# A change to a kernel

A Trainium2 kernel in raw Bass. Each change is traced through the code before it is run; then its result is given, and at the end why.

## The inputs

From the reference program:

~~~python
D_MODEL = 1024
BATCH = 1
SEQ = 256
DEPTH = 2
HEAD_DIM = 64
A_HEADS = 4
IDX_HEADS = 8
IDX_DIM = 64
DSA_TOPK_MAX = 256
DSA_IDX_SCALE = (IDX_HEADS ** -0.5) * (IDX_DIM ** -0.5)
B_HEADS = 4
MOBA_BLOCK = 256
MOBA_TOPK = 3
MOBA_Q_CHUNK = 64
C_HEADS = 8
Q_BLOCK = 128
D_FF = 2816
ROPE_THETA = 10000.0
RMS_EPS = 1e-6
A_WIDTH = A_HEADS * HEAD_DIM
B_WIDTH = B_HEADS * HEAD_DIM
C_WIDTH = C_HEADS * HEAD_DIM
MIX_WIDTH = A_WIDTH + B_WIDTH + C_WIDTH
IN_SIZES = (A_WIDTH, HEAD_DIM, HEAD_DIM, IDX_HEADS * IDX_DIM, IDX_DIM, IDX_HEADS,
            B_WIDTH, B_WIDTH, B_WIDTH,
            C_WIDTH, C_WIDTH, C_WIDTH, C_HEADS, C_WIDTH)
IN_WIDTH = sum(IN_SIZES)
CTX_LEN = 256
GRID_W = 64
N_EVEN = (DEPTH + 1) // 2
N_ODD = DEPTH // 2
EPS = 1e-6
ML_HEADS = 4
ML_DQK = 128
ML_DV = 128
ML_CHUNK = 64
ML_QK_W = ML_HEADS * ML_DQK
ML_W = ML_HEADS * ML_DV
ML_GATES = 4 * ML_HEADS
GLA_HEADS = 4
GLA_DK = 64
GLA_DV = 128
GLA_LR = 16
GLA_TAU = 16.0
GLA_CHUNK = 32
RW_HEAD = 64
def setup_inputs(seed=0):
    out = dict(first_inputs(seed))
    for name, value in second_inputs(seed + 1).items():
        if name != "x":
            out[name + "_2"] = value
    return out
def setup_inputs(seed=0):
    import zlib
    import numpy as np
    out = dict(_drawn_inputs(seed))
    spreads = {}
    factors = {'a_q_norm': 5.354,
     'a_k_norm': 4.771,
     'b_q_norm': 5.813,
     'b_k_norm': 6.247,
     'c_q_norm': 5.351,
     'c_k_norm': 4.983,
     'norm_g_2': 3.111,
     'ffn_conv_b_2': 8.0,
     'ev_conv_b_2': 200.0,
     'ev_gla_b_2': 5.902,
     'ev_head_g_2': 113.06,
     'rw_w1_2': 176.774,
     'rw_w2_2': 172.854,
     'rw_a0_2': 5.859,
     'rw_a1_2': 5.848,
     'rw_a2_2': 5.867,
     'rw_w0_2': 3.816}
    for name, (base, spread) in spreads.items():
        noise = np.random.default_rng([zlib.crc32(name.encode()), seed]).standard_normal(out[name].shape)
        drawn = base * np.exp(spread * noise) if base else spread * noise
        out[name] = jnp.asarray(drawn.astype(out[name].dtype))
    for name, factor in factors.items():
        out[name] = (out[name] * factor).astype(out[name].dtype)
    return out
~~~

## The kernel

This version passes the check below. Parts that the changes do not touch are left out, as marked.

~~~python
from contextlib import ExitStack
from collections import namedtuple
import numpy as np
import concourse.bass as bass
from concourse import mybir
F32 = mybir.dt.float32
F32R = mybir.dt.float32r
ALU = mybir.AluOpType
ACT = mybir.ActivationFunctionType
AX = mybir.AxisListType
E05 = float(np.exp(np.float64(-0.5)))
WS = 2048
# ... lines 13 to 42 left out
        self.eng, self.step, self.steps, self.before = eng, step, 0, None
# ... lines 44 to 54 left out
class Vector(Line):
# ... lines 56 to 58 left out
    def tsc(self, o, a, s1, s2, op0, op1, then=None):
        self.turn()
        if op1 is None:
            self.done(self.eng.tensor_scalar(o, a, s1, None, op0), then)
        else:
            self.done(self.eng.tensor_scalar(o, a, s1, s2, op0, op1), then)
    def stt(self, o, a, s, b, op0, op1, then=None):
        self.turn()
        self.done(self.eng.scalar_tensor_tensor(out=o, in0=a, scalar=s, in1=b, op0=op0, op1=op1), then)
# ... lines 68 to 75 left out
        self.done(self.eng.tensor_reduce(o, i, AX.X, ALU.max, negate=True), then)
# ... lines 77 to 79 left out
    def fill(self, o, v, then=None):
        self.turn()
        self.done(self.eng.memset(o, v), then)
# ... lines 83 to 92 left out
    def act(self, o, i, f, then=None, bias=0.0, scale=1.0, total=None):
        self.turn()
        if total is None:
            self.done(self.eng.activation(o, i, f, bias=bias, scale=scale), then)
        else:
            self.done(self.eng.activation(o, i, f, bias=bias, scale=scale, accum_out=total), then)
    def copy(self, o, i, then=None, scale=1.0):
        self.turn()
        self.done(self.eng.activation(o, i, ACT.Copy, scale=scale), then)
# ... lines 102 to 107 left out
        self.eng, self.taken = eng, [()] * 8
    def bank(self, b, *taken_by):
        for tick in self.taken[b]:
            self.eng.wait_ge(*tick)
        self.taken[b] = taken_by
# ... lines 113 to 116 left out
    def tr(self, o, i, ident, then=None):
# ... lines 118 to 198 left out
def program(nc, dr, out):
    ctx = ExitStack()
    with ctx:
# ... lines 202 to 205 left out
        def signal(name, keys):
            return Signal(sem(name), keys)
# ... lines 208 to 211 left out
        def bank(i):
            return psum[:, i, :]
# ... lines 214 to 244 left out
        ident = C("ident")
# ... lines 246 to 249 left out
        def xh(cols):
            return x_high[:, 0:8 * cols].rearrange("p (k t) -> p k t", k=8)
        def xl(cols):
            return x_low[:, 0:8 * cols].rearrange("p (k t) -> p k t", k=8)
# ... lines 254 to 286 left out
        stored = sem("stored")
        act_step, dve_step, pool_step = sem("act_step"), sem("dve_step"), sem("pool_step")
# ... lines 289 to 306 left out
        def mms(T, specs, then=None):
            for n, (o, l, r, a, z) in enumerate(specs):
                T.mm(o, l, r, a, z, then if n == len(specs) - 1 else None)
        def trs(T, specs, then=None):
            for n, (o, i) in enumerate(specs):
                T.tr(o, i, ident, then if n == len(specs) - 1 else None)
        FFN1 = [("f", i) for i in range(4)]
        NORMS = [("f", 0), ("m", 0), ("f", 1), ("f", 2), ("m", 1), ("f", 3), ("e", 1), ("e", 0), ("c", 4, 1),
# ... lines 315 to 329 stand in the diff
        GATES = [("e", 1), ("e", 0), ("c", 4, 1), ("c", 4, 0), ("r", 0), ("c", 5, 0)]
        md_ok = signal("md_ok", [(l, i) for l in range(2) for i in range(2)])
        def src_of(q):
            if q[0] == "f":
                g = P("ng")[:, ((q[1] % 2) * 2 + q[1] // 2) * 8:((q[1] % 2) * 2 + q[1] // 2) * 8 + 8]
                return h, (lambda k: g[:, k:k + 1]), None, 0, 256
            if q[0] == "m":
                g = P("ng")[:, (4 + q[1]) * 8:(4 + q[1]) * 8 + 8]
                return h, (lambda k: g[:, k:k + 1]), None, 0, 256
            l = 0 if q in (("e", 0), ("e", 1), ("c", 4, 0), ("c", 4, 1)) else 1
            part, w = (1 if q[0] == "c" else 0), q[-1]
            both = q != ("c", 5, 0)
            return ((hc if w else h), (lambda k: mD[:, 2 * part, k, w:w + 1]),
# ... lines 343 to 349 stand in the diff
                o = 14108 if q[0] == "c" else 13312
                x = arena[:, o:o + 3072]
# ... lines 352 to 357 stand in the diff
        XT = wide[:, 25856:29952].rearrange("p (k t) -> p k t", k=8)
        x_whole = wide[:, 8192:10240].rearrange("p (k t) -> p k t", k=8)
        ntmp = sb("ntmp", [128, 256])
        nbuf = sb("nbuf", [128, 48])
        nsm = [nbuf[:, 24 * i:24 * i + 24] for i in range(2)]
        def nsmall(q):
            return nsm[NORMS.index(q) % 2]
# ... lines 365 to 371 left out
        def rows_ready(q, n, t):
# ... lines 373 to 379 stand in the diff
            src = src_of(q)[0]
            sm = nsmall(q)
            for t in range(2):
                A.eng.wait_ge(*rows_ready(q, n, t))
                A.act(scratch_of(q)[1], src[:, t, 512 * n:512 * n + 512], ACT.Square, sq_ok(q) if n and t else None,
                      scale=1.0 / 32, total=sm[:, 2 * n + t:2 * n + t + 1])
        def norm_root(A, q):
            sm = nsmall(q)
            A.eng.wait_ge(*ms_ok[q])
            A.act(sm[:, 16:18], sm[:, 16:18], ACT.Sqrt, rs_ok(q))
        def norm_act(A, q):
            src, scale, shift, c0, cols = src_of(q)
            se = A.eng
            if q not in RAW + CONV:
                A.act(nsmall(q)[:, 20:21], ident[:, 0:1], ACT.Sqrt)
                for n in range(2):
                    norm_squares(A, q, n)
                norm_root(A, q)
            if q == FFN1[0]:
                split_act(A, ("gu", 0, 0))
                se.wait_ge(ld_prm, 16)
# ... lines 401 to 407 stand in the diff
                if shift is None:
                    A.act(o, p, ACT.Identity, xh_ok((q, k)), scale=scale(k))
                else:
                    A.act(o, p, ACT.Identity, xh_ok((q, k)), scale=scale(k), bias=shift(k))
                if q in SHARED and k % 2 == 0:
                    A.act(whole_of(q, k), p, ACT.Identity, xw_ok((q, k)), scale=scale(k), bias=shift(k))
# ... lines 414 to 419 left out
        def norm_factors(D, q):
            ve = D.eng
            sm = nsmall(q)
            ve.wait_ge(*sq_ok[q])
            D.stt(sm[:, 8:10], sm[:, 0:2], 1e-6, sm[:, 2:4], ALU.add, ALU.add)
            D.recip(sm[:, 16:18], sm[:, 8:10], ms_ok(q))
            ve.wait_ge(*rs_ok[q])
            if q[-1] == 0 and q == ("e", 0):
# ... lines 428 to 438 stand in the diff
            if q not in CONV:
                norm_factors(D, q)
# ... lines 441 to 443 left out
            for k in range(8):
                ve.wait_ge(*xh_ok[q, k])
                hi = xh(cols)[:, k, c0:c0 + 256].bitcast(F32)
                lo = xl(cols)[:, k, c0:c0 + 256]
                p = bank(norm_bank(q, k))[:, 0:256]
                if q in SHARED and k % 2 == 0:
                    ve.wait_ge(*xw_ok[q, k])
                    D.tt(lo, whole_of(q, k), hi, ALU.subtract, xl_ok((q, k)))
# ... lines 452 to 458 stand in the diff
                key = LAST[q]
# ... lines 460 to 465 left out
        def norm_pe(T, q):
            te = T.eng
# ... lines 468 to 474 stand in the diff
                    T.mm(bank(b)[:, 128 * t:128 * t + 128], src[:, t, 128 * k:128 * k + 128], scratch_of(q)[0][:, t, :],
                         True, True, xt_mm((q, k)) if t else None)
# ... lines 477 to 491 left out
        IMG = arena[:, 11264:12056].rearrange("p (i r c) -> p i r c", i=2, r=6)
        IMC = arena[:, 12056:12572].rearrange("p (i c) -> p i c", i=2)
        ACC = arena[:, 12572:14108].rearrange("p (i t) -> p i t", i=3)
        CPROD = arena[:, 17180:18204].rearrange("p (a t) -> p a t", a=4)
        CY = arena[:, 11264:15360].rearrange("p (b n) -> p b n", n=1024)
# ... lines 497 to 511 left out
        def y_done(i, n, tb):
            if i < 4:
                return h_ok[("f", i), n, tb]
            return yd_ok[i, n, tb] if tb % 2 else ya_ok[i, n, tb]
        def ffn_pe(T, i):
            te = T.eng
            tok = 512 if i == 4 else 256
            norms = norms_of(i)
            for q in norms:
                norm_pe(T, q)
            x_hi, x_lo = xh(tok), xl(tok)
            for f in range(22):
# ... lines 524 to 526 left out
                for half in range(2):
                    b = 2 * (f % 3) + half
                    T.bank(b, prod_ok[i, f] if half else (silu_ok[i, f] if i < 4 else img_ok[i, f]))
                    for k in range(8):
                        if f == 0 and half == 0:
                            for q in norms:
                                te.wait_ge(*xl_ok[q, k])
                        o = 1024 * half + 128 * k
                        if not wt:
                            T.mm(bank(b)[:, 0:tok], raw(key)[:, o:o + 128], x_whole[:, k, :], k == 0, k == 7,
                                 None if k < 7 else w_free(key) if half else gate_mm((i, f)))
                            continue
                        mms(T, products(bank(b)[:, 0:tok], [y[:, o:o + 128] for y in wt],
                                        [x_hi[:, k, :], x_lo[:, k, :]], k == 0, k == 7),
                            None if k < 7 else w_free(key) if half else gate_mm((i, f)))
# ... lines 542 to 548 left out
            for n in range(2):
                for g in range(6):
# ... lines 551 to 557 left out
                    for tb in tbs:
# ... lines 559 to 561 left out
                        for k in range(chunks(g)):
                            c = slice(128 * tb, 128 * tb + 128)
# ... lines 564 to 586 left out
                        mod_turn_pe(T, 1, 11)
        def ffn_act(A, i):
# ... lines 589 to 599 stand in the diff
                bg = bank(2 * (f % 3))
                se.wait_ge(*gate_mm[i, f])
# ... lines 602 to 605 left out
                else:
                    if f >= 2:
                        se.wait_ge(*conv_ok[i, f - 2])
                    else:
                        se.wait_ge(*cleared[i])
                    if i == 4:
                        A.copy(IMC[:, f % 2, 1:257], bg[:, 0:256])
                    A.copy(IMG[:, f % 2, 1:5, 1:65], bg[:, lat0:lat0 + 256].rearrange("p (r c) -> p r c", r=4),
# ... lines 614 to 630 left out
            for n in range(2):
                for g in range(6):
# ... lines 633 to 646 left out
                    if n and g == 1:
                        for q in GATED[i]:
                            gate_squares(A, q, 0)
                    if i == 4 and (n, g) == (0, 1):
                        mod_act(A, 1, 11)
                if i >= 4:
# ... lines 653 to 662 stand in the diff
            A.eng.wait_ge(*conv_ok[i, f])
            a = ACC[:, f % 3, 0:512 if i == 4 else 256]
# ... lines 665 to 682 left out
        def conv_taps(D, i, f):
            l, lat0 = i - 4, 256 if i == 4 else 0
            g, a = IMG[:, f % 2, :, :], ACC[:, f % 3, :]
            al = a[:, lat0:lat0 + 256].rearrange("p (r c) -> p r c", r=4)
            D.eng.wait_ge(*img_ok[i, f])
            D.tsc(al, g[:, 0:4, 0:64], w9[:, l, 0, f:f + 1], fcb[:, l, f:f + 1], ALU.mult, ALU.add)
            for j in range(1, 9):
                r, c = j // 3, j % 3
                D.stt(al, g[:, r:r + 4, c:c + 64], w9[:, l, j, f:f + 1], al, ALU.mult, ALU.add,
                      conv_ok((i, f)) if j == 8 and i == 5 else None)
            if i == 4:
                ac = a[:, 0:256]
                D.tsc(ac, IMC[:, f % 2, 0:256], w9[:, l, 3, f:f + 1], fcb[:, l, f:f + 1], ALU.mult, ALU.add)
                for j in (1, 2):
                    D.stt(ac, IMC[:, f % 2, j:j + 256], w9[:, l, 3 + j, f:f + 1], ac, ALU.mult, ALU.add,
# ... lines 698 to 704 left out
                 ALU.mult, prod_ok((i, f)))
        cleared = signal("cleared", [4, 5])
# ... lines 707 to 715 stand in the diff
                mod_vectors(D, 1, 4)
            for f in range(22):
# ... lines 718 to 741 left out
            for n in range(2):
                for g in range(6):
# ... lines 744 to 757 left out
                    if n and g == 2:
                        for q in GATED[i]:
                            gate_mult(D, q, 0)
                        if i == 4:
                            ve.wait_ge(*gb_mm[("c", 4, 0), 1])
                            mod_final(D, 1, 0)
                            mod_final(D, 1, 1)
                for tb in range(2 if i < 4 else 0):
                    ve.wait_ge(*down_done(i, n, tb))
                    d = h[:, tb, 512 * n:512 * n + 512]
                    D.stt(d, bank(down_bank(i, n, tb)), 0.5, d, ALU.mult, ALU.add, h_ok((("f", i), n, tb)))
# ... lines 769 to 776 stand in the diff
        PP = arena[:, 0:7584].rearrange("p (b n) -> p b n", b=2)
        HT = arena[:, 7584:12704].rearrange("p (a t) -> p a t", a=20)
# ... lines 779 to 797 left out
        HEADS = ([("a", i, 4 + i // 2, i % 2, 19, V0) for i in range(4)]
# ... lines 799 to 801 left out
        QKCOLS = [slice(576, 1408), slice(1408, 2432)]
# ... lines 803 to 868 left out
        def mod_vectors(D, l, n):
            place, spad, _ = spare_of(l, n)
            D.fill(spad, 0.0)
# ... lines 872 to 881 left out
        def mixer_pe(T, l):
# ... lines 883 to 886 left out
            for n in range(8):
                w = WIN[n]
                for g in TWO:
# ... lines 890 to 892 left out
                    for tb in TWO:
# ... lines 894 to 897 left out
                        for k in range(4):
                            if n == 0 and tb == 0:
                                te.wait_ge(*xl_ok[("m", l), 4 * g + k])
# ... lines 901 to 954 left out
        def index_scores(T, l, tb, j, b):
# ... lines 956 to 959 left out
            half = slice(64 * (j % 2), 64 * (j % 2) + 64)
# ... lines 961 to 986 left out
        def scores_pe(T, l, it):
# ... lines 988 to 996 left out
            for a, hd in enumerate(heads):
                _, _, qi, half, ki, _ = HEADS[hd]
# ... lines 999 to 1157 left out
        def mixer_dve(D, l):
# ... lines 1159 to 1183 left out
            for g in (1, 0):
                for n in TWO:
                    for tb in () if g else TWO:
                        ve.wait_ge(*(w_free["out", l, n, 0] if tb else out_mm[l, n]))
                        d = h[:, tb, 512 * n:512 * n + 512]
                        D.tt(d, bank(2 * n + tb), d, ALU.add, h_ok((("m", l), n, tb)))
# ... lines 1190 to 1210 left out
        def behind_dve(D, l):
            ve = D.eng
            def means(ph, tb):
# ... lines 1214 to 1217 left out
                D.tsc(a, a, 8.0 / 64, 8e-6, ALU.mult, ALU.add)
# ... lines 1219 to 1240 left out
            for stop in range(16):
# ... lines 1242 to 1255 left out
                elif stop == 11:
# ... lines 1257 to 1259 left out
                    D.stt(v, u, -1.0, u, ALU.mult, ALU.min, lfv_ok(l))
                    D.tsc(wi, PP[:, :, IW0:IW0 + 8], (8 ** -0.5) * (64 ** -0.5), None, ALU.mult, None)
# ... lines 1262 to 1267 left out
                elif stop == 15:
                    ve.wait_ge(*lfx_ok[l])
                    D.stt(lf3, u, 0.0, v, ALU.min, ALU.subtract, lf_ok(l))
                yield
        def index_dve(D, l):
            ve = D.eng
            m8 = small[:, 200:208]
            for tb in TWO:
                N = 128 * (tb + 1)
                for j in range(8):
                    if j % 4 == 0:
                        ve.wait_ge(*rl_ok[l, tb, j // 2 + 1])
                    D.stt(WK[:, 0:N], RL[tb][j // 4][:, j % 4, 0:N], wi[:, tb, j:j + 1], WK[:, 0:N] if j else cm[tb],
# ... lines 1281 to 1288 left out
                D.tsc(AM[:, tb, 0:N], WK[:, 0:N], -2e38, -1e30, ALU.is_ge, ALU.mult)
# ... lines 1290 to 1293 left out
            D.eng.wait_ge(*qk_mm[l, it])
            D.peak(st[:, it % 4, 0:2], bank(QKB[it % 3]).rearrange("p (a t) -> p a t", a=2)[:, :, 0:N], mx_ok((l, it)))
# ... lines 1296 to 1304 stand in the diff
            sm = small[:, 224 + 12 * (i % 2):236 + 12 * (i % 2)]
            dst = hc if q[-1] else h
            if q[0] == "c":
                y, scr = CY[:, 0:2] if q[-1] or q[1] == 5 else CY[:, 2:4], arena[:, 15360:15872]
            elif q[0] == "e":
                y, scr = YO[:, 0:2] if q[-1] else YO[:, 2:4], arena[:, 10256:10768]
            else:
                y, scr = RYO, wide[:, 20480:20992]
            return dst, y, 2 * (q[0] == "c") + 1, q[-1], scr, sm, (0, 2, 2, 4, 4, 4)[i]
        def gate_ready(q, n, j):
            if q[0] == "c":
                return y_done(q[1], n, j if q[-1] or q[1] == 5 else 2 + j)
            if q[0] == "e":
                return (eo_d if j else eo_a)[n, j if q[-1] else 2 + j]
# ... lines 1319 to 1329 stand in the diff
            A.eng.wait_ge(*gm_ok[q])
            A.act(sm[:, 8:10], sm[:, 8:10], ACT.Sqrt, gr_ok(q))
        def gate_pe(T, q):
            dst, y, col, w, scr, sm, b = gate_of(q)
            T.eng.wait_ge(*md_ok[1 if q[0] == "r" or q[1] == 5 else 0, 1 if q[0] == "c" else 0])
            for n in TWO:
                T.bank(b + n, gd_ok[q, n])
# ... lines 1337 to 1368 stand in the diff
        MOG = arena[:, 6160:10256].rearrange("p (b n) -> p b n", b=4)
        Y8 = arena[:, 10256:14352].rearrange("p (b n) -> p b n", b=4)
# ... lines 1371 to 1384 left out
        RB, RG = [[arena[:, 10256 + 1024 * j + 512 * i:10768 + 1024 * j + 512 * i] for i in TWO] for j in TWO]
        gc, em, dn = [arena[:, 18512 + 32 * i:18544 + 32 * i] for i in range(3)]
        YO = QK.rearrange("p (b n) -> p b n", b=4)
# ... lines 1388 to 1460 left out
        def both(one, other):
            live = [one, other]
# ... lines 1463 to 1466 left out
        def ev_pe(T):
# ... lines 1468 to 1470 left out
            for q in (("e", 1), ("e", 0)):
                for k in range(8):
                    te.wait_ge(*xl_ok[q, k])
# ... lines 1474 to 1601 left out
        def gates_turned(T, z, what):
            te = T.eng
            if what == "gc":
                T.bank(7, row_d[z, "gc"])
                te.wait_ge(*row_d[z, "g"])
                src, b = RG[z], 7
            else:
# ... lines 1609 to 1611 left out
                src = RB[z]
# ... lines 1613 to 1656 left out
        def mlstm_dve(D):
            ve = D.eng
            for t in range(4):
# ... lines 1660 to 1664 left out
                for z in [x for x in TWO if t == x]:
# ... lines 1666 to 1670 left out
                    for a0, a1, step in [(0, 512, 1)] if z == 0 else [(255, None, -1), (511, 255, -1)]:
                        src = RG[z][0:4, a0:a1:step]
# ... lines 1673 to 1893 left out
        def gla_dve(D):
            ve = D.eng
            D.fill(GKZ, 0.0)
            for t in TICKS:
                for u in unit_at(t, 5):
                    ve.wait_ge(*gl_mm["dx", t])
                    D.tsc(GDX, bank(0), 1360.0, -1360.0, ALU.min, ALU.max, gl_d(("cl", t)))
                if t == 15:
                    ve.wait_ge(*gl_mm["at", 11])
                    D.fill(GKZ, 0.0)
# ... lines 1904 to 1907 left out
                for u in unit_at(t, 6):
# ... lines 1909 to 1912 left out
                    for n in (1, 2):
                        c = chunk_order(u // 2)[n]
                        D.stt(GSS[:, 128 * n:128 * n + 128], GSS[:, 128 * n - 128:128 * n], bl[:, c:c + 1],
# ... lines 1916 to 1950 left out
        def ev_act(A):
            se = A.eng
            norm_act(A, ("e", 0))
            for c in range(13):
                se.wait_ge(*ef_done(c))
                p = bank(c % 4)
                if c < 8:
                    A.act(q4[:, c, :, :], p.rearrange("p (s t) -> p s t", s=2), ACT.Identity, ef_a(c),
                          scale=cw[:, 1, c:c + 1], bias=P("cb")[:, c:c + 1])
                elif c < 12:
                    A.copy(GQ[:, c - 8, :], p, ef_a(c), scale=0.125 if c < 10 else 1.0)
# ... lines 1962 to 1994 left out
            A.act(small[:, 216:217], ident[:, 0:1], ACT.Sqrt)
            split_act(A, ("evo", 1, 0))
            se.wait_ge(*ym_ok[0])
            A.act(small[:, 96:128], small[:, 96:128], ACT.Sqrt, yq_ok(0))
            for k in range(8):
                se.wait_ge(*yt_mm[k])
                A.act(xh(512)[:, k, :], bank(k), ACT.Identity, yh_ok(k), scale=P("hg2")[:, k:k + 1])
            for n in TWO:
                for g in TWO:
                    if ("evo", n, g) not in LATE_ACT:
                        split_on(split_act, A, ("evo", n, g))
                    if n and g == 0:
                        gate_squares(A, ("e", 1), 0)
                        gate_squares(A, ("e", 0), 0)
# ... lines 2009 to 2018 stand in the diff
            mod_vectors(D, 0, 8)
            for c in range(13):
                if c < 8:
# ... lines 2022 to 2024 left out
                    D.stt(y[:, :, 1:256], x[:, :, 0:255], cw[:, 0, c:c + 1], y[:, :, 1:256], ALU.mult, ALU.add)
                    D.stt(y[:, :, 0:255], x[:, :, 1:256], cw[:, 2, c:c + 1], y[:, :, 0:255], ALU.mult, ALU.add, ef_d(c))
# ... lines 2027 to 2032 left out
            D.fill(MV[:, :, :, 128:129], 1.0)
# ... lines 2034 to 2047 left out
            for i in range(3):
                x, a, b = log_parts(i)
                D.stt(a, x, -1.0, x, ALU.mult, ALU.min, lsn_d(i))
            for i in range(3):
                x, a, b = log_parts(i)
                ve.wait_ge(*lsn_a[i])
                D.stt(x, x, 0.0, a, ALU.min, ALU.subtract, lsn_ok(i))
            both(gla_dve(D), mlstm_dve(D))
            D.tsc(small[:, 32:64], small[:, 0:32], 1.0 / 128, 1e-6, ALU.mult, ALU.add)
# ... lines 2057 to 2059 left out
            for k in range(10):
# ... lines 2061 to 2063 left out
                if k > 1:
                    ve.wait_ge(*yh_ok[k - 2])
                    D.stt(xl(512)[:, k - 2, :], bank(k - 2), P("hg2")[:, k - 2:k - 1], xh(512)[:, k - 2, :].bitcast(F32),
                          ALU.mult, ALU.subtract, yl_ok(k - 2))
            split_dve(D, ("evo", 1, 0))
            for n in TWO:
                for g in TWO:
                    if ("evo", n, g) not in LATE_DVE:
                        split_on(split_dve, D, ("evo", n, g))
                    if n and g == 0:
                        gate_mult(D, ("e", 1), 0)
                        gate_mult(D, ("e", 0), 0)
                        D.fill(IMG, 0.0)
                        D.fill(IMC, 0.0, cleared(4))
# ... lines 2078 to 2091 stand in the diff
        K, KK, AK = [wide[:, 12288 + 4096 * i:16384 + 4096 * i].rearrange("p (k t) -> p k t", k=8) for i in range(3)]
        TH, GS, TA = wide[:, 24576:25088], wide[:, 25088:25344], wide[:, 25344:25856]
        R = hc[:, :, :].rearrange("p b (k t) -> p (b k) t", t=256)
        BV = XMAT[0][:, 0:2048].rearrange("p (k t) -> p k t", k=8)
        YZ = XMAT[0][:, 2048:4096].rearrange("p (c k v) -> p c k v", c=4, k=8)
        VZ = XMAT[1].rearrange("p (c k v) -> p c k v", c=8, k=8)
# ... lines 2098 to 2101 left out
        RYO = wide[:, 12288:14336].rearrange("p (b n) -> p b n", b=2)
        mu = P("mu").rearrange("p (i k) -> p i k", i=6)
# ... lines 2104 to 2131 left out
        MIXES = (4, 2, 1, 5, 0, 3)
# ... lines 2133 to 2135 left out
        mix_ok = signal("mix_ok", [(4, k) for k in range(8)] + list(MIXES[1:]))
# ... lines 2137 to 2217 left out
        def scan_pe(T, g):
# ... lines 2219 to 2233 left out
            def one(key, *terms):
# ... lines 2235 to 2563 left out
        def low_rank(T, i):
# ... lines 2565 to 2567 left out
            if i != 4:
                te.wait_ge(*mix_ok[i])
            w = raw((name,))
            x, cols = (XMH[0], 256) if i == 5 else (XM[0], 512)
            T.bank(b, rw_act["low", i])
            for k in range(8):
                if i == 4:
                    te.wait_ge(*mix_ok[i, k])
                T.mm(bank(b)[0:rows, 0:cols], w[:, rows * k:rows * k + rows], x[:, k, :], k == 0, k == 7,
                     w_free((name,)) if k == 7 else None)
        def feature(T, i, k, x, cols, taken):
# ... lines 2579 to 2582 left out
            for c in range(8):
                o = 256 * c + 128 * (k % 2)
                T.mm(bank(k % 4)[:, 0:cols], w[:, o:o + 128], x[:, c, :], c == 0, c == 7,
# ... lines 2586 to 2592 left out
        def rwkv_pe(T):
            te = T.eng
            for q in RAW:
# ... lines 2596 to 2606 left out
            te.wait_ge(*mix_ok[2])
            for k in range(8):
                feature(T, 1, k, XM[1], 512, k_ok[k])
# ... lines 2610 to 2615 left out
            te.wait_ge(*mix_ok[0])
            for k in range(8):
# ... lines 2618 to 2620 left out
                for j in (2 * k - 8, 2 * k - 7) if k > 3 else ():
                    T.bank(4 + j % 4, n4_ok[j])
                    for a in TWO:
                        T.mm(bank(4 + j % 4)[64 * a:64 * a + 64, :], ident[0:16, 2 * j + a:2 * j + a + 1].to_broadcast([16, 64]),
                             ROOTS, True, True, rw_mm(("kb", j)) if a else None)
            te.wait_ge(*mix_ok[3])
            for k in range(8):
                feature(T, 2, k, XM[1], 512, rw_dve["v", k] if k % 2 else rw_act["v", k])
# ... lines 2629 to 2661 left out
        def features(T, i, x, lo, done, taken_d, taken_a):
            for k in range(8):
# ... lines 2664 to 2668 left out
                for c in range(8):
                    o = 256 * c + 128 * (k % 2)
                    T.mm(bank(k % 4)[:, 0:512 - lo], w[:, o:o + 128], x[:, c, lo:512], c == 0, c == 7,
# ... lines 2672 to 2680 stand in the diff
            norm_root(A, RAW[1])
            norm_act(A, RAW[0])
            norm_act(A, RAW[1])
# ... lines 2684 to 2687 left out
            for k in range(8):
                se.wait_ge(*tile_done(1, k))
                A.act(KK[:, k, :], bank(k % 4), ACT.Identity, scale=kv[:, 0, k:k + 1])
                if k > 5:
                    se.wait_ge(*rw_mm["kk", k - 6])
                A.act(SQUARES[k % 6], bank(k % 4), ACT.Square, rw_act(("kk", k)), scale=kv[:, 0, k:k + 1])
                if k in BESIDE_KEYS:
                    low_act(A, BESIDE_KEYS[k])
            A.act(small[:, 216:217], ident[:, 0:1], ACT.Sqrt)
            se.wait_ge(*rw_mm["kk", 7])
            A.act(ROOTS, bank(6)[0:16, :], ACT.Sqrt, rw_act(("root", 0)))
# ... lines 2699 to 2704 left out
            A.act(small[:, 216:217], ident[:, 0:1], ACT.Sigmoid)
# ... lines 2706 to 2712 left out
            for n in TWO:
                se.wait_ge(*wo_mm[n])
                A.copy(RYO[:, 0, 512 * n:512 * n + 512], bank(2 * n), wo_a(n))
                gate_squares(A, ("r", 0), n)
            gate_root(A, ("r", 0))
# ... lines 2718 to 2732 left out
        def mix(D, i, to, lo=0):
            for k in range(8):
                D.stt(to[:, k, :], XX[:, k, lo:512], mu[:, i, k:k + 1], XT[:, k, lo:512], ALU.mult, ALU.add,
                      mix_ok(i) if k == 7 else None)
# ... lines 2737 to 2739 left out
        def unit_keys(D, j):
            D.eng.wait_ge(*rw_mm["kb", j])
            D.tt(KK[:, j, :], KK[:, j, :], bank(4 + j % 4), ALU.mult)
# ... lines 2743 to 2779 stand in the diff
            for k in range(8):
                ve.wait_ge(*rw_act["kk", k])
                D.tsc(K[:, k, :], AK[:, k, :], kv[:, 1, k:k + 1], okv[:, k:k + 1], ALU.mult, ALU.add)
# ... lines 2783 to 2789 left out
            D.tsc(ROOTS, ROOTS, 1e-12, None, ALU.max, None)
            D.recip(ROOTS, ROOTS, rq_ok(0))
            ve.wait_ge(*w_free["rkv", 1, 3])
            mix(D, 3, XM[1])
# ... lines 2794 to 2805 left out
            for k in range(8):
                D.stt(BV[:, k, :], R[:, k, :], kv[:, 2, k:k + 1], K[:, k, 256:512], ALU.mult, ALU.mult, rw_dve(("rk", k)))
# ... lines 2808 to 2810 left out
            for i in range(8):
                ve.wait_ge(*rw_mm["vz", i])
                value_rows(D, i, 1, rw_dve(("vz", i)))
                if i == 0:
                    ve.wait_ge(*rw_act["v", 6])
# ... lines 2816 to 2828 stand in the diff
            T = Tensor(eng)
# ... lines 2830 to 2858 left out
        def _(eng):
# ... lines 2860 to 2862 left out
            D.tt(pick, ident[:, 0:2], ident[:, 32:34], ALU.add)
            for i in (64, 96):
                D.tt(pick, pick, ident[:, i:i + 2], ALU.add)
# ... lines 2866 to 2878 left out
        def _(eng):
# ... lines 2880 to 2885 left out
            eng.wait_ge(*h_ok[("m", 1), 1, 1])
# ... lines 2887 to 2892 left out
        def _(eng):
# ... lines 2894 to 2896 left out
            for key, src, w in plan:
# ... lines 2898 to 2902 left out
                    eng.wait_ge(*w_free[slot_before[key]])
                if key in AFTER_SCAN:
# ... lines 2905 to 2913 stand in the diff
    out = {}
    out["ident"] = (i == j)
# ... lines 2916 to 2931 left out
def cols(a):
    return a.reshape(-1, 8, 128).transpose(2, 0, 1).reshape(128, -1)
def params(x):
    out = {}
    out["ng"] = cols(np.concatenate([x["ffn1_norm"], x["ffn2_norm"], x["mix_norm"]]))
# ... lines 2937 to 3098 left out
~~~

## The check

Each version is built for the chip and then run in the instruction-level simulator with its race detector on. The run must end, and the outputs must be finite and agree with the reference within bounds. A version can fail by a data race, a semaphore race, a deadlock, NaN or inf, wrong values, a read of memory that it has not written, or a refusal by the build. The simulator fills memory that was never written with NaN and refuses most reads of bytes that still belong to an earlier tile. The race detector takes semaphore waits and drains, with what follows from them, as order. Queue order serves between TensorE's matmuls and transposes, except in the row-tile case below; on another engine it does not order a compute instruction's write after an earlier compute instruction's read, whatever the distance. It also counts as data races, when nothing orders them, two engines on one PSUM bank and 32-partition quadrant, reads included; two matmuls from different row tiles of one tiling mode into one bank and quadrant; and two Pool instructions in which different Q7 cores both read or both write the same 16 partitions, the cores being counted from each operand's start partition. A wait on an engine's compute instruction covers its earlier compute instructions. Most reads of SBUF or PSUM bytes last written under another tensor's name are refused, padding included.

## Change 1, to the kernel above

~~~diff
--- before.py
+++ after.py
@@ -315,15 +315,14 @@
                  ("c", 4, 0), ("r", 1), ("r", 0), ("c", 5, 0)]
         RAW = (("r", 1), ("r", 0))
         CONV = (("c", 4, 1), ("c", 4, 0))
-        SHARED = (("e", 1), ("e", 0)) + CONV
+        SHARED = (("e", 1), ("e", 0)) + CONV + (("c", 5, 0),)
         sq_ok = signal("sq_ok", NORMS)
         ms_ok = signal("ms_ok", NORMS)
         rs_ok = signal("rs_ok", NORMS)
         xs_ok = signal("xs_ok", [(q, t) for q in NORMS for t in range(2)])
         xt_mm = signal("xt_mm", [(q, k) for q in NORMS for k in range(8)])
-        xh_ok = signal("xh_ok", [(q, k) for q in NORMS for k in range(0, 8, 2 if q in RAW else 1)])
+        xh_ok = signal("xh_ok", [(q, k) for q in NORMS for k in range(8)])
         xw_ok = signal("xw_ok", [(q, k) for q in SHARED for k in (0, 2, 4, 6)])
-        xr_ok = signal("xr_ok", [(q, k) for q in RAW for k in (1, 3, 5, 7)])
         xl_ok = signal("xl_ok", [(q, k) for q in NORMS if q not in RAW for k in range(8)])
         STAGES = [("f", 0), ("m", 0), ("f", 1), ("f", 2), ("m", 1), ("f", 3)]
         h_ok = signal("h_ok", [(s, n, tb) for s in STAGES for n in range(2) for tb in range(2)])
@@ -343,7 +342,7 @@
                     (lambda k: mT[l][:, 3 * part, k, w:w + 1]), 256 if both and not w else 0, 512 if both else 256)
         def scratch_of(q):
             if q in RAW:
-                x = XMAT[0]
+                x = XMAT[1]
                 d = x[:, 256 * q[1]:256 * q[1] + 256]
                 return d.rearrange("p (t j) -> p t j", t=2), x[:, 2048:2560]
             else:
@@ -352,6 +351,8 @@
             d = x[:, 256:512] if q == ("c", 4, 0) else x[:, 0:256]
             return d.rearrange("p (t j) -> p t j", t=2), x[:, 2048:2560]
         def whole_of(q, k):
+            if q == ("c", 5, 0):
+                return x_whole[:, k, :]
             o = (14108 if q[0] == "c" else 13312) + 512 + 128 * k
             return arena[:, o:o + 256]
         XMAT = [wide[:, 4096 * (1 + i):4096 * (2 + i)] for i in range(2)]
@@ -373,7 +374,7 @@
             if q not in SOURCE:
                 return (ld_x if q == ("f", 0) else ld_ctx), 16
             s = SOURCE[q]
-            return h_ok[s, n, t] if s in STAGES else ga_ok[s, n]
+            return h_ok[s, n, t] if s in STAGES else ga_ok[s, n, t]
         def norm_bank(q, k):
             return (0, 1, 4, 5)[k % 4] if q == ("e", 1) else k
         def norm_squares(A, q, n):
@@ -401,7 +402,7 @@
             to = XT if q in RAW else xh(cols)
             if shift is not None:
                 se.wait_ge(*md_ok[1 if q[0] == "r" or q[1] == 5 else 0, 1 if q[0] == "c" else 0])
-            for k in range(0, 8, 2 if q in RAW else 1):
+            for k in range(8):
                 se.wait_ge(*xt_mm[q, k])
                 o = to[:, k, c0:c0 + 256]
                 p = bank(norm_bank(q, k))[:, 0:256]
@@ -428,11 +429,6 @@
                 ve.wait_ge(*xt_mm[q[:-1] + (1,), 7])
             for t in range(2):
                 D.tsc(scratch_of(q)[0][:, t, :], ident, sm[:, 16 + t:17 + t], None, ALU.mult, None, xs_ok((q, t)))
-        def norm_rows(D, q):
-            src, scale, shift, c0, cols = src_of(q)
-            for k in (1, 3, 5, 7):
-                D.eng.wait_ge(*xt_mm[q, k])
-                D.tsc(XT[:, k, c0:c0 + 256], bank(norm_bank(q, k))[:, 0:256], scale(k), shift(k), ALU.mult, ALU.add, xr_ok((q, k)))
         def norm_dve(D, q):
             src, scale, shift, c0, cols = src_of(q)
             ve = D.eng
@@ -452,7 +448,7 @@
                 elif shift is None:
                     D.stt(lo, p, scale(k), hi, ALU.mult, ALU.subtract, xl_ok((q, k)))
                 else:
-                    x = x_whole[:, k, :] if q == ("c", 5, 0) else ntmp[:, :]
+                    x = whole_of(q, k) if q == ("c", 5, 0) else ntmp[:, :]
                     D.tsc(x, p, scale(k), shift(k), ALU.mult, ALU.add)
                     D.tt(lo, x, hi, ALU.subtract, xl_ok((q, k)))
             if q in LAST:
@@ -468,7 +464,7 @@
             src = src_of(q)[0]
             for k in range(8):
                 b = norm_bank(q, k)
-                T.bank(b, (xr_ok if k % 2 else xh_ok)[q, k] if q in RAW else xl_ok[q, k])
+                T.bank(b, xh_ok[q, k] if q in RAW else xl_ok[q, k])
                 for t in range(2):
                     if k == 0:
                         te.wait_ge(*xs_ok[q, t])
@@ -589,11 +585,13 @@
             se = A.eng
             lat0 = 256 if i == 4 else 0
             if i == 4:
-                A.act(nsmall(CONV[0])[:, 20:21], ident[:, 0:1], ACT.Sqrt)
-                for q in CONV:
-                    norm_squares(A, q, 0)
-                    norm_squares(A, q, 1)
-                    norm_root(A, q)
+                norm_squares(A, CONV[0], 0)
+                gate_root(A, GATES[1])
+                norm_squares(A, CONV[0], 1)
+                norm_root(A, CONV[0])
+                for n in range(2):
+                    norm_squares(A, CONV[1], n)
+                norm_root(A, CONV[1])
             for q in norms_of(i):
                 norm_act(A, q)
             for f in range(22):
@@ -653,10 +651,12 @@
                     for tb in ((0, 2) if i == 4 else (0,)):
                         se.wait_ge(*down_done(i, n, tb))
                         A.copy(CY[:, tb, 512 * n:512 * n + 512], bank(down_bank(i, n, tb)), ya_ok((i, n, tb)))
-            for q in GATED[i]:
-                gate_squares(A, q, 1)
-            for q in GATED[i]:
-                gate_root(A, q)
+                        if n and tb == 0:
+                            gate_squares(A, GATED[i][0], 1)
+            if i >= 4:
+                gate_root(A, GATED[i][0])
+            if i == 4:
+                gate_squares(A, GATED[i][1], 1)
         GATED = {i: [] for i in range(4)}
         GATED.update({4: [("c", 4, 1), ("c", 4, 0)], 5: [("c", 5, 0)]})
         def conv_gelu(A, i, f):
@@ -707,9 +707,6 @@
         def ffn_dve(D, i):
             ve = D.eng
             norms = norms_of(i)
-            if i == 5:
-                D.fill(IMG, 0.0)
-                D.fill(IMC, 0.0, cleared(i))
             for q in norms:
                 norm_dve(D, q)
             if i == 4:
@@ -769,8 +766,12 @@
                 for tb in () if i < 4 else (1, 3) if i == 4 else (1,):
                     ve.wait_ge(*down_done(i, n, tb))
                     D.copy(CY[:, tb, 512 * n:512 * n + 512], bank(down_bank(i, n, tb)), yd_ok((i, n, tb)))
-            if i != 4:
-                gates_dve(D, GATED[i])
+                    if i == 4 and n and tb == 1:
+                        gate_factors(D, GATES[2])
+                        gate_mult(D, GATES[2], 1)
+                    if i == 5 and n:
+                        gate_mult(D, GATES[5], 1, (0,))
+                        gate_end(D, GATES[5])
         TWO = range(2)
         WIN = [512] * 7 + [208]
         IW0, CF0, V0, BV0, CV0, CG0 = 2432, 2440, 2448, 2512, 2768, 3280
@@ -1296,9 +1297,11 @@
         def mod_final(D, l, i):
             D.stt(mD[:, 2 * i, :, :], mT[l][:, 3 * i + 1, :, :], 1.0, bc(ng2[:, l, 2 * i, :], 2), ALU.add, ALU.mult)
             D.tt(mD[:, 2 * i + 1, :, :], mT[l][:, 3 * i + 2, :, :], bc(ng2[:, l, 2 * i + 1, :], 2), ALU.mult, md_ok((l, i)))
-        gb_mm, ga_ok = [signal(x, [(q, n) for q in GATES for n in TWO]) for x in ("gb_mm", "ga_ok")]
+        gb_mm = signal("gb_mm", [(q, n) for q in GATES for n in TWO])
+        ga_ok = signal("ga_ok", [(q, n, j) for q in GATES for n in TWO for j in TWO])
         BESIDE = (GATES[0:2], GATES[2:4], GATES[4:5], GATES[5:6])
-        gs_ok, gd_ok = [signal(x, [(q, n) for qs in BESIDE for n in TWO for q in qs]) for x in ("gs_ok", "gd_ok")]
+        gs_ok = signal("gs_ok", [(q, n, j) for qs in BESIDE for n in TWO for q in qs for j in TWO])
+        gd_ok = signal("gd_ok", [(q, n) for qs in BESIDE for n in TWO for q in qs])
         gm_ok, gr_ok = [signal(n, GATES) for n in ("gm_ok", "gr_ok")]
         def gate_of(q):
             i = GATES.index(q)
@@ -1319,11 +1322,11 @@
             return (wo_d if j else wo_a)[n]
         def gate_squares(A, q, n):
             dst, y, col, w, scr, sm, b = gate_of(q)
-            if n:
+            if n == 0 and (q[0], q[-1]) != ("e", 0):
                 A.act(small[:, 216:217], ident[:, 0:1], ACT.Sqrt)
             for j in TWO:
                 A.eng.wait_ge(*gate_ready(q, n, j))
-                A.act(scr, y[:, j, 512 * n:512 * n + 512], ACT.Square, gs_ok((q, n)) if j else None, scale=1.0 / 32,
+                A.act(scr, y[:, j, 512 * n:512 * n + 512], ACT.Square, gs_ok((q, n, j)), scale=1.0 / 32,
                       total=sm[:, 2 * n + j:2 * n + j + 1])
         def gate_root(A, q):
             sm = gate_of(q)[5]
@@ -1337,32 +1340,40 @@
                 for k in range(4):
                     T.mm(bank(b + n)[:, 128 * k:128 * k + 128], mD[:, col, 4 * n + k, w:w + 1].to_broadcast([128, 128]),
                          ident, True, True, gb_mm((q, n)) if k == 3 else None)
-        def gate_mult(D, q, n):
+        def gate_mult(D, q, n, js=TWO):
             dst, y, col, w, scr, sm, b = gate_of(q)
-            D.eng.wait_ge(*gs_ok[q, n])
             D.eng.wait_ge(*gb_mm[q, n])
-            for j in TWO:
+            for j in js:
+                D.eng.wait_ge(*gs_ok[q, n, j])
                 yj = y[:, j, 512 * n:512 * n + 512]
                 D.tt(yj, yj, bank(b + n), ALU.mult, gd_ok((q, n)) if j else None)
         def gate_factors(D, q):
             sm = gate_of(q)[5]
-            D.eng.wait_ge(*gs_ok[q, 1])
+            D.eng.wait_ge(*gs_ok[q, 1, 1])
             D.stt(sm[:, 4:6], sm[:, 0:2], 1e-6, sm[:, 2:4], ALU.add, ALU.add)
             D.recip(sm[:, 8:10], sm[:, 4:6], gm_ok(q))
-            gate_mult(D, q, 1)
         def gate_add(D, q, n):
             dst, y, col, w, scr, sm, b = gate_of(q)
             D.eng.wait_ge(*gr_ok[q])
             for j in TWO:
                 d = dst[:, j, 512 * n:512 * n + 512]
                 D.stt(d, y[:, j, 512 * n:512 * n + 512], sm[:, 8 + j:9 + j], d, ALU.mult, ALU.add,
-                      ga_ok((q, n)) if j else None)
-        def gates_dve(D, qs):
-            for q in qs:
-                gate_factors(D, q)
-            for q in qs:
-                for n in TWO:
-                    gate_add(D, q, n)
+                      ga_ok((q, n, j)))
+        def gate_end(D, q):
+            gate_factors(D, q)
+            gate_mult(D, q, 1, (1,))
+            for n in TWO:
+                gate_add(D, q, n)
+        def gates_end(D, one, other, norms):
+            gate_add(D, one, 0)
+            gate_factors(D, other)
+            gate_add(D, one, 1)
+            gate_mult(D, other, 1, (0,))
+            norm_factors(D, norms[0])
+            gate_mult(D, other, 1, (1,))
+            for n in TWO:
+                gate_add(D, other, n)
+            norm_factors(D, norms[1])
         FOUR = range(4)
         QK = arena[:, 0:4096]
         MV = arena[:, 4096:6160].rearrange("p (b h v) -> p b h v", b=4, h=4)
@@ -2009,10 +2020,10 @@
                 for tb in (0, 2):
                     se.wait_ge(*eo_mm[n, tb])
                     A.copy(YO[:, tb, 512 * n:512 * n + 512], bank(4 * n + tb), eo_a((n, tb)))
-            for q in GATES[0:2]:
-                gate_squares(A, q, 1)
-            for q in GATES[0:2]:
-                gate_root(A, q)
+                    if n and tb == 0:
+                        gate_squares(A, GATES[0], 1)
+            gate_root(A, GATES[0])
+            gate_squares(A, GATES[1], 1)
         def ev_dve(D):
             ve = D.eng
             norm_dve(D, ("e", 0))
@@ -2078,14 +2089,10 @@
                 for tb in (1, 3):
                     ve.wait_ge(*(w_free["evo", n, 1] if tb == 3 else eo_mm[n, tb]))
                     D.copy(YO[:, tb, 512 * n:512 * n + 512], bank(4 * n + tb), eo_d((n, tb)))
-            for q in GATES[0:2]:
-                gate_factors(D, q)
-            gate_add(D, GATES[0], 0)
-            gate_add(D, GATES[0], 1)
-            gate_add(D, GATES[1], 0)
-            norm_factors(D, CONV[0])
-            gate_add(D, GATES[1], 1)
-            norm_factors(D, CONV[1])
+                    if n and tb == 1:
+                        gate_factors(D, GATES[0])
+                        gate_mult(D, GATES[0], 1)
+            gates_end(D, GATES[0], GATES[1], CONV)
         XX = wide[:, 0:4096].rearrange("p (k t) -> p k t", k=8)
         XM = [x.rearrange("p (k t) -> p k t", k=8) for x in XMAT]
         XMH = [XMAT[0][:, 2048 * i:2048 * i + 2048].rearrange("p (k t) -> p k t", k=8) for i in range(2)]
@@ -2672,9 +2679,9 @@
                          None if c < 7 else w_free(key) if k % 2 else done(k // 2))
         def rwkv_act(A):
             se = A.eng
-            A.act(nsmall(RAW[0])[:, 20:21], ident[:, 0:1], ACT.Sqrt)
-            for n in TWO:
-                norm_squares(A, RAW[0], n)
+            norm_squares(A, RAW[0], 0)
+            gate_root(A, GATES[3])
+            norm_squares(A, RAW[0], 1)
             norm_root(A, RAW[0])
             norm_squares(A, RAW[1], 0)
             norm_squares(A, RAW[1], 1)
@@ -2743,37 +2750,30 @@
             D.tt(AK[:, j, :], AK[:, j, :], KK[:, j, :], ALU.mult, n4_ok(j))
         def rwkv_dve(D):
             ve = D.eng
-            for q in GATES[2:4]:
-                gate_factors(D, q)
-            gate_add(D, GATES[2], 0)
-            gate_add(D, GATES[2], 1)
-            gate_add(D, GATES[3], 0)
-            norm_factors(D, RAW[0])
-            gate_add(D, GATES[3], 1)
-            norm_factors(D, RAW[1])
+            gates_end(D, GATES[2], GATES[3], RAW)
             D.tsc(okv, kv[:, 1, :], -1.0, 1.0, ALU.mult, ALU.add)
-            norm_rows(D, RAW[0])
-            ve.wait_ge(*xh_ok[RAW[0], 6])
             for q, n in enumerate((1, -1, 1, -1)):
                 a, b = max(n, 0), 256 + min(n, 0)
+                ve.wait_ge(*xh_ok[RAW[0], 2 * q + 1])
                 D.tt(XX[:, 2 * q:2 * q + 2, a:b], XT[:, 2 * q:2 * q + 2, a - n:b - n], XT[:, 2 * q:2 * q + 2, a:b], ALU.subtract)
                 e = 0 if n > 0 else 255
                 D.tsc(XX[:, 2 * q:2 * q + 2, e:e + 1], XT[:, 2 * q:2 * q + 2, e:e + 1], -1.0, None, ALU.mult, None)
-            norm_rows(D, RAW[1])
-            ve.wait_ge(*xh_ok[RAW[1], 6])
             for c in FOUR:
+                ve.wait_ge(*xh_ok[RAW[1], c])
                 d, s = [x[:, c, 256:512].rearrange("p (r c) -> p r c", r=4) for x in (XX, XT)]
                 a, b, e = (1, 64, 0) if c < 2 else (0, 63, 63)
                 n = 1 if c < 2 else -1
                 D.tt(d[:, :, a:b], s[:, :, a - n:b - n], s[:, :, a:b], ALU.subtract)
                 D.tsc(d[:, :, e:e + 1], s[:, :, e:e + 1], -1.0, None, ALU.mult, None)
+                D.stt(XM[0][:, c, :], XX[:, c, :], mu[:, 4, c:c + 1], XT[:, c, :], ALU.mult, ALU.add, mix_ok((4, c)))
             for q, n in ((2, 64), (3, -64)):
+                ve.wait_ge(*xh_ok[RAW[1], 2 * q + 1])
                 a, b = 256 + max(n, 0), 512 + min(n, 0)
                 D.tt(XX[:, 2 * q:2 * q + 2, a:b], XT[:, 2 * q:2 * q + 2, a - n:b - n], XT[:, 2 * q:2 * q + 2, a:b], ALU.subtract)
                 e = 256 if n > 0 else 448
                 D.tsc(XX[:, 2 * q:2 * q + 2, e:e + 64], XT[:, 2 * q:2 * q + 2, e:e + 64], -1.0, None, ALU.mult, None)
-            for k in range(8):
-                D.stt(XM[0][:, k, :], XX[:, k, :], mu[:, 4, k:k + 1], XT[:, k, :], ALU.mult, ALU.add, mix_ok((4, k)))
+                for k in (2 * q, 2 * q + 1):
+                    D.stt(XM[0][:, k, :], XX[:, k, :], mu[:, 4, k:k + 1], XT[:, k, :], ALU.mult, ALU.add, mix_ok((4, k)))
             mix(D, 2, XM[1])
             ve.wait_ge(*w_free[("ra1",)])
             mix(D, 1, XM[0])
@@ -2816,13 +2816,17 @@
                 ve.wait_ge(*rw_mm["bv", i])
                 D.tt(BV[:, i, :], bank(2 + i % 2)[:, 0:256], VT[:, i, 256:512], ALU.mult, rw_dve(("bv", i)))
             lead(outputs_dve(D, 0), outputs_dve(D, 1))
+            D.fill(IMG, 0.0)
+            D.fill(IMC, 0.0, cleared(5))
             split_three(split_dve, D, 4)
             for n in TWO:
+                if n:
+                    gate_mult(D, GATES[4], 1, (0,))
                 ve.wait_ge(*w_free["rwo", n, 1])
                 D.copy(RYO[:, 1, 512 * n:512 * n + 512], bank(2 * n + 1), wo_d(n))
                 if n == 0:
-                    gate_mult(D, ("r", 0), 0)
-            gates_dve(D, GATES[4:5])
+                    gate_mult(D, GATES[4], 0)
+            gate_end(D, GATES[4])
         block = ctx.enter_context(nc.Block())
         @block.tensor
         def _(eng):
@@ -2905,9 +2909,12 @@
                     for g in TWO:
                         eng.wait_ge(*sc_mm[g][15, "y"])
                 eng.dma_start(raw(key), src).then_inc(slot_in[slot_of[key]], 16)
-            eng.wait_ge(*ga_ok[("c", 5, 0), 1])
-            eng.dma_start(out, h[:, :, :]).then_inc(stored, 16)
-            eng.wait_ge(stored, 16)
+            for n in TWO:
+                for j in TWO:
+                    half = slice(512 * n, 512 * n + 512)
+                    eng.wait_ge(*ga_ok[("c", 5, 0), n, j])
+                    eng.dma_start(out[:, j, half], h[:, j, half]).then_inc(stored, 16)
+            eng.wait_ge(stored, 64)
 def constants():
     i = np.arange(128)[:, None]
     j = np.arange(128)[None, :]
~~~

### Trace

1. Hunks in order.
 - `SHARED` gains ("c",5,0); `xh_ok` gets all eight k for RAW; `xr_ok` goes.
 - RAW scratch moves from `XMAT[0]` (wide 4096:8192) to `XMAT[1]` (wide 8192:12288); `whole_of` maps ("c",5,0) to `x_whole`.
 - `ga_ok` is keyed per row block j; ACT writes every RAW column; `norm_rows` goes.
 - `norm_dve`, `norm_pe`: names follow.
 - `ffn_act`: gate roots and squares are reordered; the `IMG`/`IMC` fill leaves `ffn_dve`.
 - `gs_ok` is keyed per j; `gate_mult` takes `js`; `gate_end` and `gates_end` are new.
 - `ev_act`, `ev_dve`, `rwkv_act`, `rwkv_dve` use them; XX and the first mix go per column.
 - The fill lands in `rwkv_dve`; the output DMA becomes four of 16 each.

2. Does the key order of each Signal match issue order? `gs_ok` for the first group: e1 n0 j0,j1; e0 n0 j0,j1; e1 n1 j0,j1; e0 n1 j0,j1. ACT issues `gate_squares` e1 0, e0 0, then e1 1 after the tb 0 copy of n=1, then e0 1. Match. The c4 group has the same shape; r0 and c50 stand alone. `gd_ok` fires only at j=1: e1 0, e0 0, e1 1, e0 1, and `js=(0,)` adds none. `ga_ok`: e1 (0,0),(0,1),(1,0),(1,1), then e0; `gates_end` finishes `one` before `other`. `gm_ok` and `gr_ok` follow GATES. `xh_ok` for RAW: `norm_act` r1 k 0..7, then r0 k 0..7, as in NORMS. `mix_ok((4, k))`: c=0..3, then 4,5 and 6,7, in order.

3. Can the evo tail deadlock? DVE at n=1, tb=1 copies and signals `eo_d((1,1))`, then `gate_factors(GATES[0])` waits `gs_ok[e1,1,1]`. ACT reaches it after `eo_a((1,0))`; its j=1 wait is `eo_d[1,1]`, just given. ACT then copies tb 2, which needs PE only, and `gate_root(e1)` waits `gm_ok`, given by DVE. `gate_mult(e1,1)` needs `gb_mm[e1,1]`. `gate_pe` issues n=0 and n=1 in one call, and DVE has already passed `gb_mm[e1,0]`; the T.bank of bank 1 waits an n=0 copy. It proceeds.

4. `gates_end(e1, e0, CONV)`: `gate_add(e1,0)` waits `gr_ok[e1]`, done. `gate_factors(e0)` waits `gs_ok[e0,1,1]`, the last act of `ev_act`. ACT in `ffn_act(4)` squares c41 n=0 on `ga_ok[e1,0,t]`, then roots e0 on `gm_ok[e0]`, already issued; squares n=1 on `ga_ok[e1,1,t]`, then `norm_root`. DVE's `norm_factors(c41)` waits `sq_ok` and `rs_ok`, both reachable. PE's `norm_pe(c41)` at k=3 holds on bank 3 until `gd_ok[e0,1]`; DVE's next `gate_mult(..., (1,))` needs no PE result beyond `gb_mm`. `gate_add(e0)` finds `gr_ok[e0]`, and c40's squares use the new `ga_ok`. The cycle closes open-ended in every branch: none. With c41, c40, RAW the same holds, with `gate_root(GATES[3])` in `rwkv_act`.

5. FFN tails. i=4: DVE at n=1, tb=1 waits `gs_ok[c41,1,1]`; ACT needs `ya_ok[4,1,0]` and `yd_ok[4,1,1]`, both earlier. `gb_mm` for c40, and so for c41, was passed at g=2. Gate banks 2,3 were taken while down sums were open, and `gd_ok` guards their reuse, so DVE's read of bank 3 meets no down matmul. i=5: `gate_mult(...,(0,))` needs `gs_ok[c50,1,0]`, `gate_end` the j=1 one; ACT's `gate_root` follows its squares. For i<4, `GATED[i]` is empty and nothing is issued.

6. `rwkv_dve` tail, n=1: `gate_mult(r0,1,(0,))` comes before `wo_d(1)`. ACT's `gs_ok[r0,1,0]` waits `wo_a[1]` only; j=1 waits `wo_d[1]`. Since `gs_ok` is per j, DVE passes, copies, then waits for j=1. Had the wait stayed at j=1, it would have been circular.

7. Scratch at `XMAT[1]`: who still holds those bytes? ACT's first square waits `ga_ok[c41,0,0]`; DVE issues it after the tb 3 copy of FFN 4, which waits the last down matmul. Earlier PE reads are therefore covered. The next writer is `mix(D, 2, XM[1])`, after DVE waited `xh_ok[RAW[1],7]`, which ACT posts after `xt_mm[RAW[1],7]`; PE's scratch reads are done. `XM[0]` columns 0..3 are now written while PE may still read scratch, but scratch no longer lies there.

8. XX per column: q=0 waits `xh_ok[RAW[0],1]` and reads XT columns 0,1; q=3 waits 7. For c=0..3 each needs XT second half of c only; q=2 needs 5, q=3 needs 7. `XM[0][c]` reads both halves of XX, both written by DVE earlier. ACT's writes at 256:512 do not touch the 0:256 halves DVE reads. `norm_act` retains the `md_ok` wait, so scale and shift for odd k are ready.

9. x_whole for c50: for k=0 ACT writes `xh`, then `x_whole`, both reading the bank; DVE waits `xw_ok` and does not read the bank. For k=1 only ACT's first read exists, then DVE after `xh_ok`. Engines alternate, so the PSUM collision that the Trainium skill describes per bank and quadrant does not occur. PE reads `x_whole` after `xl_ok`, which follows `xw_ok`. Older reads of wide 8192:10240 precede `ga_ok[r0]`.

10. The moved fill writes arena 11264:12572 during RWKV. CY overlaps it; c40's last CY read is `gate_add` on DVE, before RWKV, and ACT's squares are covered by `gs_ok`. The printed RWKV buffers (K, KK, AK, XT, RYO, BV, VZ, r scratch) are in wide, on whose bytes arena also lies (`XT` overlaps the fill), but DVE issues the fill only after `lead(outputs_dve(D, 0), outputs_dve(D, 1))`. Some RWKV buffers and the split targets are left out, so an arena use there cannot be excluded. FFN 5's CY writes come after its conv. `cleared(5)` still follows `cleared(4)`.

11. Output: each DMA waits its own `ga_ok[c50,n,j]`, in key order; the four pieces tile h. 4×16 = 64 matches `eng.wait_ge(stored, 64)`, the only printed wait on it. Intermediate values are not used.

12. Values: the `js` split multiplies each (n,j) once; `gate_factors` no longer multiplies, and every caller does so separately. All six gates get n=0 and n=1 once.

13. Weighing: no printed line gives a race, cycle or wrong count. The riskiest new access is the scratch in `XMAT[1]`, closed by `ga_ok` before and `xh_ok[RAW[1],7]` after; the residue is the unseen arena use at the early fill. The forecast is a pass.

Verdict before the run: it passes the check (chance of passing: 80 in 100).

### Result

The version passed the check. It also gave the right result on a Trainium2 chip.

## Why change 1 passed

A near version failed with a data race:

~~~text
RaceCondition: Single-core race (core 0)
WRITE(wide_57) without proper synchronization with prior op READ(wide_57) which is PE instruction #10847, but this WRITE is only synchronized with PE instructions through #10834.
Prior Instruction I-12373 :  PE Matmult wait:S[xh_ok]>=88 out=[dt.float32@psum_set+3584:[[4096, 128], [1, 128]]] in=[dt.float32@wide_57_set+4096:[[33024, 128], [1, 128]], dt.float32@h_set+896:[[2048, 128], [1, 128]]] start_tensor_calc=True stop_tensor_calc=True tile_size=(128, 128) tile_position=(0, 0) 
[cut]
~~~

From that version to this one:

~~~diff
--- before.py
+++ after.py
@@ -343,5 +343,5 @@
         def scratch_of(q):
             if q in RAW:
-                x = XMAT[0]
+                x = XMAT[1]
                 d = x[:, 256 * q[1]:256 * q[1] + 256]
                 return d.rearrange("p (t j) -> p t j", t=2), x[:, 2048:2560]
~~~

The riskiest place is the per-column mix. Inside `for c in FOUR`, DVE waits only `xh_ok[RAW[1], c]` and then writes `XM[0][:, c, :]`, which is `XMAT[0]`. PE may still be reading the RAW scratch for later k. The line `x = XMAT[1]` puts that scratch at wide 8192 and up. Its next printed writer, `mix(D, 2, XM[1])`, follows the wait on `xh_ok[RAW[1], 7]`, which ACT posts after `xt_mm` of k = 7.

The near version kept `XMAT[0]`. Its message names a PE read at wide+4096, output at PSUM 3584 = 7 × 512 and h+896 = 7 × 128: the `norm_pe` matmul of ("r", 0), k = 7, t = 0. Its wait of 88 = 11 × 8 fits `xh_ok` of ("r", 1), 7. The write is covered through 10834. If the ids count matmuls only, the 13 between are exactly the distance from k = 0, t = 1. So the writer is likely the c = 0 mix, columns 0:512 of `XMAT[0]`, after `xh_ok[("r", 0), 0]`; the message does not name it.

Before the change `XMAT[0]` was safe: `norm_rows` waited for `xt_mm` of k = 7 before any mix. The deciding rule, from the check and the message: a compute instruction's write needs a wait or a drain, with what follows from them, that covers another engine's earlier read of the same bytes.

The trace in hindsight. The forecast was right for the real reason. Step 7 decided it: it saw `XM[0]` columns "written while PE may still read scratch", and that the scratch had moved. The same step gave the wait of 7 that covers `mix(D, 2, XM[1])`, and step 8 found that wait again at q = 3. No step's conclusion is found false. Step 10 is loose: the `CY` rows under the fill are those of ("c", 4, 1), `CY[:, 0:2]`, while those of ("c", 4, 0) start at 13312; both are last read by `gate_add` in `gates_end` at the head of `rwkv_dve`, not before it, so the fill still comes later on DVE. Step 4 (the sources of the norm squares), step 7's first wait and step 9's "Older reads" lean on the left-out `SOURCE` or on unseen users of `XMAT[1]`. Step 10 left open an unseen arena use at the early fill of `IMG` and `IMC`; the pass settles that for the checker, and the chip's right result agrees with it. Recounted: 4 × 16 = 64, and the arena span 11264:12572 both stand.

To carry over. When one wait for a whole buffer is split into per-column waits, check that each early write does not land on scratch that another engine still reads for later columns. Take the scratch's address and its last reader from the code.
